# A change to a kernel

A Trainium2 kernel in raw Bass. Each change is traced through the code before it is run; then its result is given, and at the end why.

## The inputs

From the reference program:

~~~python
D_MODEL = 1024
BATCH = 1
SEQ = 256
DEPTH = 2
N_HEADS = 16
HEAD_DIM = D_MODEL // N_HEADS
N_KV_GROUPS = 4
HEADS_PER_GROUP = N_HEADS // N_KV_GROUPS
N_BRANCH = 3
CMP_LEN = 32
CMP_STRIDE = 16
CMP_HIDDEN = 4 * HEAD_DIM
SLC_LEN = 64
SLC_TOP_N = 16
WINDOW = 512
Q_BLOCK = 64
D_FF = 2816
CONV_WIDTH = 3
RMS_EPS = 1e-6
NEG_INF = -1e30
FORCE_SCORE = 1e30
GRID_W = 64
CTX_LEN = 256
N_MIXERS = 3
Q_BLOCK_2 = 128
ROPE_BASE = 10000.0
NORM_EPS = 1e-6
DIFF_DH = 64
DIFF_HEADS = D_MODEL // (2 * DIFF_DH)
GQA_DH = 128
GQA_HEADS = D_MODEL // GQA_DH
GQA_KV_HEADS = max(GQA_HEADS // 4, 1)
GQA_GROUP = GQA_HEADS // GQA_KV_HEADS
GLA_HEADS = 4
GLA_DK = D_MODEL // 2
GLA_DV = D_MODEL
GLA_DK_H = GLA_DK // GLA_HEADS
GLA_DV_H = GLA_DV // GLA_HEADS
GLA_GATE_RANK = 16
GLA_TAU = 16.0
GLA_CHUNK = 64
FFN_HIDDEN = ((8 * D_MODEL // 3 + 255) // 256) * 256
N_A = len(range(0, DEPTH, N_MIXERS))
N_B = len(range(1, DEPTH, N_MIXERS))
N_C = len(range(2, DEPTH, N_MIXERS))
def setup_inputs(seed=0):
    out = dict(first_inputs(seed))
    for name, value in second_inputs(seed + 1).items():
        if name != "x":
            out[name + "_2"] = value
    return out
def setup_inputs(seed=0):
    import zlib
    import numpy as np
    out = dict(_drawn_inputs(seed))
    spreads = {}
    factors = {'ada_b': 2.814,
     'kv_norm_g': 3.07,
     'kv_ada_b': 8.0,
     'cmp_pos': 3.199,
     'ada_b_2': 5.0,
     'norm1_g_2': 8.0,
     'norm2_g_2': 8.0,
     'diff_q_norm_2': 8.0,
     'diff_k_norm_2': 8.0,
     'diff_lambda_q1_2': 64.0,
     'diff_lambda_k1_2': 64.0,
     'diff_lambda_q2_2': 8.0,
     'diff_lambda_k2_2': 8.0,
     'diff_subln_2': 8.0,
     'gqa_q_norm_2': 8.0,
     'gqa_k_norm_2': 8.0}
    for name, (base, spread) in spreads.items():
        noise = np.random.default_rng([zlib.crc32(name.encode()), seed]).standard_normal(out[name].shape)
        drawn = base * np.exp(spread * noise) if base else spread * noise
        out[name] = jnp.asarray(drawn.astype(out[name].dtype))
    for name, factor in factors.items():
        out[name] = (out[name] * factor).astype(out[name].dtype)
    return out
~~~

## The kernel

This version passes the check below. Parts that the changes do not touch are left out, as marked.

~~~python
from contextlib import ExitStack, contextmanager
import concourse.bass as bass
import numpy as np
from concourse import mybir
F32 = mybir.dt.float32
F32R = mybir.dt.float32r
ALU = mybir.AluOpType
ACT = mybir.ActivationFunctionType
AX_X = mybir.AxisListType.X
P = 128
D = 1024
KC = D // P
SEQ = 256
FF = 2816
FC = FF // P
UNIT = 2048
WCOL = UNIT // KC
RING = 3
ADA_RING = 2
EPS = 1e-6
DH = 64
HEADS = 16
GROUPS = 4
R = HEADS // GROUPS
CMP_LEN, CMP_STRIDE = 32, 16
N_CMP = (SEQ - CMP_LEN) // CMP_STRIDE + 1
NB = GROUPS * N_CMP
# ... lines 28 to 32 left out
VEC_UNITS = 4
# ... lines 34 to 42 left out
    def done(self, ins, sem, label=None, by=1):
# ... lines 44 to 48 left out
    def at(self, label):
        return 1 if self.known is None else self.known[label]
def trace(nc, t, io, out, stop):
    ctx = ExitStack()
    with ctx:
        def sb(name, shape, dt=F32):
            return ctx.enter_context(nc.sbuf_tensor(name, shape, dt))
        def sem(name):
            return ctx.enter_context(nc.semaphore(name))
        stage = sb("stage", [P, RING, UNIT])
        w_hi = sb("w_hi", [P, RING, UNIT], F32R)
        w_lo = sb("w_lo", [P, RING, UNIT], F32R)
        ada = sb("ada", [P, ADA_RING, UNIT])
        xs = sb("xs", [P, 4, D])
        h_hi = sb("h_hi", [P, KC * 512], F32R)
        h_lo = sb("h_lo", [P, KC * 512], F32R)
        mid = sb("mid", [P, FC * 512])
        silu_t = sb("silu_t", [P, 2, 512])
        gate_b = sb("gate_b", [P, 2, D])
        diag = sb("diag", [P, 2, 512])
        ident = sb("ident", [P, P])
# ... lines 70 to 77 left out
        w2 = sb("w2", [P, 4, DH])
        gsig = sb("gsig", [P, 2, 48])
        astat = sb("astat", [P, 2, 8, 4])
        bank_all = ctx.enter_context(nc.psum_tensor("bank", [P, 8, 512], F32))
        bank = [bank_all[:, i, :] for i in range(8)]
        norm_s = sb("norm_s", [P, 8, 8])
        q_scale = sb("q_scale", [P, KC])
        w_landed = [sem(f"w_landed{i}") for i in range(RING)]
        ada_landed = [sem(f"ada_landed{i}") for i in range(ADA_RING)]
        hi_done = sem("hi_done")
        lo_done = sem("lo_done")
        w_used = sem("w_used")
        first_landed = [sem(f"first_landed{n}") for n in range(FIRST)]
        cmp_landed = sem("cmp_landed")
        ada_used = sem("ada_used")
        ada_rowed = sem("ada_rowed")
        ada_sum = sem("ada_sum")
        ada_col = sem("ada_col")
        acc_s = sem("acc_s")
# ... lines 97 to 102 stand in the diff
        rows_landed = sem("rows_landed")
        cond_landed = sem("cond_landed")
        x_landed = sem("x_landed")
        late_landed = sem("late_landed")
        tables_landed = sem("tables_landed")
        lam_landed = sem("lam_landed")
        pe_s = sem("pe_s")
        dve_s = sem("dve_s")
        act_s = sem("act_s")
        pool_s = sem("pool_s")
# ... lines 113 to 170 left out
        def ada_src(p):
# ... lines 172 to 176 left out
            if v < 20:
                return io["ada_w"][1], v - 11
# ... lines 179 to 191 stand in the diff
            N["vec"] += nvec + (s["pv"] is not None)
            N["chunk"] += 2 * steps if kind in ("ffn", "conv") else 0
# ... lines 194 to 200 stand in the diff
        half, one = 0.5, 1.0
        add("ffn", io["ffn_w_in"][0, 0], io["ffn_w_out"][0, 0], 256, 5, 0, norm_col(0, 0, 0), norm_col(0, 0, 1), half, 11, 2, 11)
        add("conv", io["a_w_in"][0], io["a_w_out"][0], 256, 2, 3, norm_col(0, 1, 0), norm_col(0, 1, 1), one, 4, 3, 4)
# ... lines 204 to 224 left out
        subs = subs[:stop]
# ... lines 226 to 233 left out
        def for_steps(eng, s, f):
            f(0, None)
            with eng.Fori(1, 3) as i:
                f(0, i)
# ... lines 238 to 270 left out
        def after_kv(s):
            return s["n"] > 0 and subs[s["n"] - 1]["kind"] == "kv"
# ... lines 273 to 324 left out
        def d_max(J, m_=slice(0, 2)):
# ... lines 326 to 360 left out
        def groups(s, tt):
            return ((0, 4), (4, 4)) if tt == 0 and not s["A"] else ((0, 1), (1, 1), (2, 2), (4, 2), (6, 2))
        def group_of(s, k, tt):
            return max(k0 for k0, n in groups(s, tt) if k0 <= k)
# ... lines 365 to 377 left out
        def h_at(buf, s, k, tt, n=1):
# ... lines 379 to 386 left out
        def early_half(s):
            return s is not None and s["kind"] == "diff"
        def dve_lo(s):
            return s["T"] == 256 and not s["A"]
        def tight(s):
            return s["n"] > 0 and s["T"] == 256 and not s["A"]
        def early_upd(prev):
# ... lines 394 to 407 stand in the diff
        at = [KEEP]
# ... lines 409 to 415 left out
        kcT = keep(NB)
# ... lines 417 to 423 left out
        gT = hx2.rearrange("p (h n) -> p h n", h=2)
# ... lines 425 to 474 left out
        def _(sp):
            def load_unit(u, src, k, i=None, per=0, n=None):
                s = u % RING
# ... lines 478 to 484 stand in the diff
                    s = n % ADA_RING
                    if v == subs[7]["v"] and i is None:
                        sp.wait_ge(pe_s, t.at(("ada", "free")))
                    if n < FIRST + ADA_RING and i is None:
                        sp.wait_ge(*ring_free(n - FIRST))
                    else:
                        back = ring_free(n - ADA_RING + (0 if i is None else VEC_UNITS))
                        per = 8 if back[0] is acc_s else VEC_UNITS
                        sp.wait_ge(back[0], back[1] if i is None else back[1] - per + i * per)
                    c0 = j * D if i is None else i * D + j * D
                    a = src[q * 2 * P:(q + 1) * 2 * P, bass.ds(c0, D)].rearrange("(k p) n -> p k n", p=P)
# ... lines 496 to 501 stand in the diff
            sp.dma_start(xs[:, 0:2, :], io["x"][0].rearrange("(t p) d -> p t d", p=P)).then_inc(x_landed, 16)
            for n in range(FIRST):
                src, j = ada_src(n // VEC_UNITS)
                q = n % VEC_UNITS
                a = src[q * 2 * P:(q + 1) * 2 * P, j * D:(j + 1) * D].rearrange("(k p) n -> p k n", p=P)
                sp.dma_start(ada_first[n].rearrange("p (k n) -> p k n", k=2), a).then_inc(first_landed[n], 16)
# ... lines 508 to 514 stand in the diff
                sp.wait_ge(dve_s, t.at((f"s{prev['n']}", "x", 1, 1)))
                sp.wait_ge(pe_s, t.at((f"s{prev['n']}", "gate", 0, 1)))
                sp.wait_ge(ada_sum, rv(prev["v"] + prev["nvec"] - 1) + 1)
                sp.wait_ge(act_s, t.at((f"s{s['n']}", "xss", 1, 1)))
                for q in range(2):
                    for kv in range(2):
                        for dst, c, sem_ in cmp_places(q, kv):
                            src = io["cmp_w1"][kv][q * D + c.start * P:q * D + c.stop * P, :].rearrange("(c p) h -> p c h", p=P)
# ... lines 523 to 548 left out
            for s in subs:
                u = s["u"]
                if s["kind"] == "ffn":
                    first = ada_src(s["v"])
                    later = ada_src(s["v"] + 1) if s["nvec"] > 1 else (None, 0)
                    def block3(k0, i):
# ... lines 555 to 564 stand in the diff
                            if k in k_vec and has_vec(s, i):
                                src, j0 = first if i is None else (later[0], later[1] - 1)
# ... lines 567 to 574 stand in the diff
                elif s["kind"] == "conv":
                    sp.dma_start(w2[:, :, :], io["cmp_w2"].rearrange("k (h p) d -> p (k h) d", p=P)).then_inc(late_landed, 16)
                    sp.dma_start(xs[:, 2:4, :], io["ctx_2"][0].rearrange("(t p) d -> p t d", p=P)).then_inc(late_landed, 16)
# ... lines 578 to 659 left out
                t.done(g.tensor_tensor(dst, h32_pair(k), hi, ALU.subtract), pool_s, (tag, "lo", k, c))
# ... lines 661 to 678 left out
        def _(act):
            a = nc.scalar
            def split(n, i=None, per=0):
                if i is None and n >= n_units:
# ... lines 683 to 689 stand in the diff
            def mid_split(s, j, i=None, first=False):
                T = s["Td"]
                o = s["slots"]
                slot = j % RING
# ... lines 694 to 757 left out
            def affine(s, k):
                tag = f"s{s['n']}"
                act.wait_ge(pe_s, t.at((tag, "tr", 0, k // 4)))
                t.done(a.activation(h32(s, k, 0), xt(s, 0, k), ACT.Identity, scale=modc[:, s["A"], k:k + 1],
                                    bias=modv[:, mv(s, 0), k:k + 1]), act_s, (tag, "h32", k, 0))
            def hi(s, k0, n, tt):
                tag = f"s{s['n']}"
                act.wait_ge(act_s if on_act(s, k0, tt) else dve_s, t.at((tag, "h32", k0 + n - 1, tt)))
                t.done(a.copy(h_group(h_hi, s, k0, n, tt), h32_group(s, k0, n, tt)), act_s, (tag, "hi", k0, tt))
            def hi_turned(s, k0, n):
                tag = f"s{s['n']}"
                act.wait_ge(pe_s, t.at((tag, "tr", 1, 0)))
                for k in range(k0, k0 + n):
                    ins = a.activation(h_at(h_hi, s, k, 1), xt(s, 1, k), ACT.Identity, scale=modc[:, s["A"], k:k + 1],
                                       bias=modv[:, mv(s, 0), k:k + 1])
                t.done(ins, act_s, (tag, "hi", k0, 1))
# ... lines 774 to 794 left out
            def boundary(prev, s):
# ... lines 796 to 831 left out
                for tt in range(n_prev):
                    y_stats(prev, tt)
                    if tt == n_prev - 1 and s["T"] == 512:
                        act.wait_ge(w_used, nu)
                        for k in s["ks"][6:]:
                            hi_pair(s, k, s["cs"][0])
# ... lines 838 to 846 stand in the diff
                    for k0, n in groups(s, 1):
                        if k0 < 4:
# ... lines 849 to 865 left out
            def gate(s, tag, c):
                for h in range(2):
                    act.wait_ge(pe_s, t.at((tag, "gate", c, h)))
                    t.done(a.copy(gate_b[:, c, h * 512:(h + 1) * 512], gate_bank(s, h, c)[:, :]), act_s, (tag, "gateb", c, h))
# ... lines 870 to 890 left out
            def cmp_act(j):
                if j == 0:
                    act.wait_ge(dve_s, t.at("cmp_gin"))
                    t.done(a.activation(hx2, hx3, ACT.Tanh, scale=GELU_SCALE), act_s, "cmp_tanh")
                elif j == 1:
                    act.wait_ge(pe_s, t.at("cmp_turned"))
                    t.done(a.copy(gT, bank[5][:, 0:256].rearrange("p (h n) -> p h n", h=2)), act_s, "cmp_gT")
# ... lines 898 to 904 stand in the diff
                act.wait_ge(dve_s, t.at("q_scale"))
                for n in range(4):
# ... lines 907 to 1097 left out
            for si, s in enumerate(subs):
                tag = f"s{si}"
                if s["A"] == 0:
                    boundary(subs[si - 1] if si else None, s)
                if s["kind"] == "ffn":
# ... lines 1103 to 1109 stand in the diff
                        ci = 0 if i is None else i * 6
                        for q in range(2):
                            if q == 0:
                                act.wait_ge(part_done[0], s["sb"][0] + j + 1 + (0 if i is None else i * 3))
                            else:
                                act.wait_ge(w_used, u + 2 * j + 1 + ci)
                            if c + 2 * j + q >= 2 or i is not None:
# ... lines 1117 to 1128 stand in the diff
                        for q in range(3):
                            split(u + 3 * j + q + 2)
# ... lines 1131 to 1138 left out
                if s["kind"] in ("ffn", "conv"):
                    for k in range(s["Td"] // 256):
                        gate(s, tag, k)
                    if T == 512:
                        mid_split(s, 0)
# ... lines 1144 to 1149 stand in the diff
                        gate(s, tag, 0)
                    if j == 1 and i is None and early_half(nxt):
                        first_half(s, nxt)
                    if j == s["bsteps"] - 1 and i is None and early_half(nxt):
                        act.wait_ge(w_used, s["u"] + s["units"] + j - 1)
                        hi_pair(nxt, nxt["ks"][5], nxt["cs"][0])
                nxt = subs[si + 1] if si + 1 < len(subs) else None
# ... lines 1157 to 1160 left out
        def _(dve):
            v = nc.vector
            def split(n, i=None, per=0):
                if i is None and n >= n_units:
                    return
                s = n % RING
                dve.wait_ge(hi_done, n + 1 + (0 if i is None else i * per))
                v.tensor_tensor(w_lo[:, s, :], stage[:, s, :], w_hi[:, s, :].bitcast(F32), ALU.subtract).then_inc(lo_done, 1)
            def mid_split(s, j, i=None):
                T = s["Td"]
                o = s["slots"]
                slot = j % RING
                c = 2 * j * T if i is None else i * (2 * RING * T) + 2 * j * T
                r = slice(o + slot * 2 * T, o + (slot + 1) * 2 * T)
                dve.wait_ge(mhi_done, s["b"] + j + 1 + (0 if i is None else i * RING))
                v.tensor_tensor(h_lo[:, r], mid[:, bass.ds(c, 2 * T)], h_hi[:, r].bitcast(F32), ALU.subtract).then_inc(mlo_done, 1)
# ... lines 1177 to 1185 left out
                t.done(v.tensor_copy(ada_row[:, :], bank[z][:, :]), dve_s, ("half", vi))
# ... lines 1187 to 1254 left out
            def y_update(s, tt):
# ... lines 1256 to 1274 left out
                for h in range(2):
                    x = xs[:, tt, h * 512:(h + 1) * 512]
                    dve.wait_ge(dve_s, t.at((tag, "upd", tt, h)))
                    if s["post"]:
                        t.done(v.scalar_tensor_tensor(out=x, in0=upd(h), scalar=st(0, tt, 4), in1=x, op0=ALU.mult, op1=ALU.add),
# ... lines 1280 to 1291 stand in the diff
                if tight(s):
                    t.done(v.tensor_scalar(xn(tt)[:, 512:1024], xs[:, tt, 512:1024], st(1, tt, 4), None, ALU.mult), dve_s, (tag, "xnb", tt))
# ... lines 1294 to 1300 stand in the diff
                        dve.wait_ge(pool_s, t.at((tag, "lo", group_of(s, k, 0), 0)))
                    else:
                        dve.wait_ge(pool_s, t.at((src_tag, "lo", group_of(subs[s["n"] - 1], k, 0), 0)))
                        dve.wait_ge(dve_s, t.at(lo_by_dve(subs[s["n"] - 1], k, 1)))
                t.done(v.tensor_scalar(h32(s, k, tt), xt(s, tt, k), modc[:, s["A"], k:k + 1], modv[:, mv(s, 0), k:k + 1], ALU.mult, ALU.add),
                       dve_s, (tag, "h32", k, tt))
            def lo_half(s, k0):
                tag = f"s{s['n']}"
                dve.wait_ge(act_s, t.at((tag, "hi", 6 if k0 else 2, 1)))
                dve.wait_ge(dve_s, t.at((tag, "h32", k0 + 3, 1)))
                t.done(v.tensor_tensor(h_group(h_lo, s, k0, 4, 1), h32_group(s, k0, 4, 1),
                                       h_group(h_hi, s, k0, 4, 1).bitcast(F32), ALU.subtract), dve_s, lo_by_dve(s, k0, 1))
# ... lines 1313 to 1325 left out
                t.done(v.tensor_tensor(dst, h32_pair(k), hi, ALU.subtract), dve_s, (tag, "lo", k, c))
# ... lines 1327 to 1335 left out
            def boundary(prev, s):
# ... lines 1337 to 1367 left out
                else:
# ... lines 1369 to 1374 left out
                    lo_half(s, 0)
                    lo_half(s, 4)
# ... lines 1377 to 1389 stand in the diff
                        lo_half(s, 4)
                        lo_half(s, 0)
                    if s["T"] == 256:
                        split(nu + 1)
            def gate(s, tag, st):
                if st == 0:
                    dve.wait_ge(ada_col, rv(mv(s, 2)) + 1)
                gv = modv[:, mv(s, 2), 8 * st:8 * st + 8]
                if s["post"]:
                    t.done(v.scalar_tensor_tensor(out=modc[:, 2, 8 * st:8 * st + 8], in0=gv, scalar=s["weight"],
                                                  in1=cols[:, s["g_post"]:s["g_post"] + 8], op0=ALU.mult, op1=ALU.mult), dve_s, (tag, "G", st))
# ... lines 1401 to 1652 left out
            for si, s in enumerate(subs):
# ... lines 1654 to 1663 left out
                if s["kind"] == "ffn":
                    def step(j, i=None):
                        split(u + 2 * j + 2, i, 6)
# ... lines 1667 to 1673 stand in the diff
                            dve.wait_ge(silu_done, s["sc"] + 2 * j + q + 1 + k)
                            if q == 0:
                                dve.wait_ge(part_done[1], s["sb"][1] + j + 1 + (0 if i is None else i * 3))
                            else:
                                dve.wait_ge(w_used, u + 2 * j + 2 + k)
                            o = (2 * j + q) * T if i is None else i * (6 * T) + (2 * j + q) * T
                            v.tensor_tensor(mid[:, bass.ds(o, T)], silu_t[:, q, 0:T], bank[up_bank(s, j, i) + 2 + q][:, 0:T], ALU.mult).then_inc(mid_done, 1)
# ... lines 1681 to 1788 left out
        def _(pe):
# ... lines 1790 to 1817 left out
            def acc_sum(vi, z, i=None):
                pe.wait_ge(acc_s, acc_base(vi) + (8 if i is None else i * 8))
                pe.wait_ge(ada_col, rv(vi) + (0 if i is None else i - 1))
                for st in range(streams(vi)):
                    for c in range(KC):
                        if is_late(vi):
                            o = 32 * st + 4 * c
                            ins = m.matmul(bank[z][:, o:o + 4], acc[st][:, c * P:(c + 1) * P], ones[:, 0:4], start=True, stop=True)
                        else:
                            ins = m.transpose(bank[z + 2 * st + c // 4][:, c % 4 * P:(c % 4 + 1) * P], acc[st][:, c * P:(c + 1) * P], ident[:, :])
                ins.then_inc(ada_sum, 1)
# ... lines 1829 to 1876 left out
            def pair_product(s, dst, slot, q, c, first, between=()):
# ... lines 1878 to 1881 left out
                for part in range(2):
                    for k in ks:
# ... lines 1884 to 1892 left out
                        else:
                            if first:
                                pe.wait_ge(lo_s, t.at((tag, "lo", k, c)))
                            ins = m.matmul(out_, wh, h_lo[:, h0:h0 + 256], start=False, stop=(k == ks[-1]))
                    if part == 0:
# ... lines 1898 to 1903 stand in the diff
                    for part in range(2):
                        if c == s["cs"][0]:
                            pe.wait_ge(lo_done, u + part + 1)
                            if part == 1:
                                turn(s, 3)
                        for q in range(2):
                            first = part == 0 and q == 0
# ... lines 1911 to 1914 left out
            def turn(s, tt):
                tag = f"s{s['n']}"
                for h in range(2):
                    pe.wait_ge(*((dve_s if tight(s) else act_s, t.at((tag, "xnb", tt))) if h else (dve_s, t.at((tag, "xn", tt)))))
                    for k in range(4 * h, 4 * h + 4):
                        ins = m.transpose(xt(s, tt, k), xn(tt)[:, k * P:(k + 1) * P], ident[:, :])
                    t.done(ins, pe_s, (tag, "tr", tt, h))
            def gate(s, tag, c):
                if s["post"]:
                    gv = modc[:, 2, 8 * c:8 * c + 8]
                    pe.wait_ge(dve_s, t.at((tag, "G", c)))
                else:
                    gv = modv[:, mv(s, 2), 8 * c:8 * c + 8]
                    pe.wait_ge(ada_col, max(rv(mv(s, 2)), rv(s["v"] + 2) if s["dv"] else 0) + 1)
                for h in range(2):
                    if c:
                        pe.wait_ge(act_s, t.at((tag, "gateb", c - 1, h)))
                    for k in range(4):
                        ins = m.transpose(gate_bank(s, h, c)[:, k * P:(k + 1) * P], gv[:, 4 * h + k:4 * h + k + 1].broadcast_to([P, P]), ident[:, :])
                    t.done(ins, pe_s, (tag, "gate", c, h))
            def down(s, tag, after, after_s):
# ... lines 1936 to 1949 left out
                def products(j, i, tt, kcs=(0, 1), halves=((0, 1),)):
                    slot, ms = (u + j) % RING, j % RING
                    for hs in halves:
                        for kc in kcs:
                            first = i is None and j == 0 and kc == 0
                            last = j == nb - 1 and kc == 1 and i is None
                            r = o + (2 * ms + kc) * T + tt * P
                            passes = ((h_hi, w_hi), (h_hi, w_lo), (h_lo, w_hi))
# ... lines 1958 to 1964 left out
                    return ins
# ... lines 1966 to 1971 stand in the diff
                            pe.wait_ge(mid_done, s["c"] + 2 * nb)
                        if s["kind"] == "conv" and j == 0 and tt == 1:
                            pe.wait_ge(mid_done, s["c"] + 8)
# ... lines 1975 to 2090 left out
            def cmp_second():
                pe.wait_ge(act_s, t.at("cmp_gT"))
# ... lines 2093 to 2099 stand in the diff
                        ins = m.matmul(bank[4][0:N_CMP, g * DH:(g + 1) * DH], gT[:, hc, 64 + g * N_CMP:64 + (g + 1) * N_CMP],
                                       w2[:, 2 + hc, :], start=(hc == 0), stop=(hc == 1))
# ... lines 2102 to 2339 left out
            for si, s in enumerate(subs):
# ... lines 2341 to 2364 left out
                if s["kind"] == "ffn":
                    def block3(j0, i):
                        for j in range(3):
                            first = i is None and j == 0
                            if j < 2 and has_vec(s, i) and not first and not s["dv"]:
                                vec_acc(s["v"], j, i)
                            also = None
                            if after_kv(s) and i is None:
                                kv_tag = f"s{s['n'] - 1}"
                                also = ({(0, 1): (lambda: pe.wait_ge(act_s, t.at((kv_tag, "ev", 5, 0))),)},
                                        {(1, 1): (cmp_turn,)}, {(1, 0): (cmp_second,)})[j]
                            elif s["dv"] and j == 0 and i is not None:
                                also = {(0, 1): (lambda: pe.wait_ge(act_s, t.at("cmp_kept")) if after_kv(s) else None, lambda: acc_sum(s["v"], 4, i))}
                            elif seam_before(s) and i is None and j == 1:
                                also = {(0, 0): (lambda: vec_sum(seam_before(s)[0]),)}
                            elif first and s["nvec"] and not fills(s) and not s["dv"]:
# ... lines 2381 to 2399 stand in the diff
                        pe.wait_ge(ada_col, rv(v0) + 1)
                        gate(s, tag, 0)
# ... lines 2402 to 2418 left out
                if nxt and not second_pairs(nxt):
# ... lines 2420 to 2423 left out
                    if s["late"]:
                        acc_sum(s["v"] + s["late"], pause_bank(nxt))
                    if seam:
# ... lines 2427 to 2433 stand in the diff
         "kv_ada_w", "kv_ada_b", "kv_w", "cmp_pos", "cmp_w1", "cmp_w2", "b_w_in", "b_w_out", "c_2", "ctx_2", "c_ctx_2",
         "ada_w_2", "ada_b_2", "norm1_g_2", "norm2_g_2", "ffn_w_gu_2", "ffn_w_down_2", "diff_w_in_2", "diff_w_out_2",
# ... lines 2436 to 2440 left out
    half = dh // 2
# ... lines 2442 to 2445 left out
def program(nc, shapes, marks):
    io = {n: nc.dram_tensor(f"in_{n}", shapes[n], F32, kind="ExternalInput").ap() for n in NAMES + ["rope64", "rope128"]}
# ... lines 2448 to 2461 left out
~~~

## The check

Each version is built for the chip and then run in the instruction-level simulator with its race detector on. The run must end, and the outputs must be finite and agree with the reference within bounds. A version can fail by a data race, a semaphore race, a deadlock, NaN or inf, wrong values, a read of memory that it has not written, or a refusal by the build. The simulator fills memory that was never written with NaN and refuses most reads of bytes that still belong to an earlier tile.

## Change 1, to the kernel above

~~~diff
--- before.py
+++ after.py
@@ -97,6 +97,8 @@
         acc_red = sem("acc_red")
         part_done = [sem(f"part_done{i}") for i in range(3)]
         silu_done = sem("silu_done")
+        nat_done = sem("nat_done")
+        mid_turned = sem("mid_turned")
         mid_done = sem("mid_done")
         mhi_done = sem("mhi_done")
         mlo_done = sem("mlo_done")
@@ -179,13 +181,17 @@
             return io["ada_w_2"][(v - 20) // 6], (v - 20) % 6
         def norm_col(layer, sub, which):
             return col_at["norm_g"] + ((layer * 3 + sub) * 2 + which) * KC
-        plan = [("prologue",)]
-        N = dict(unit=0, vec=2, chunk=0, bstep=0, silu=0, step=[0, 0, 0])
+        def by_token(s):
+            return s["kind"] == "ffn" and s["T"] == 256
+        loads = []
+        def unit_landed(n):
+            return 16 * sum(loads[n % RING:n + 1:RING])
+        N = dict(unit=0, vec=2, chunk=0, bstep=0, silu=0, nat=0, step=[0, 0, 0])
         def add(kind, w_in, w_out, T, nvec, v0, g_pre, g_post, weight, steps, parts, bsteps, Td=None):
             hb, slots = (2048, 0) if len(subs) in (4, 5, 6) else (0, 0 if (Td or T) == 512 else 2048)
             s = dict(n=len(subs), kind=kind, Td=Td or T, hb=hb, slots=slots, A=1 if len(subs) == 4 else 0, xb=0 if T == 256 and len(subs) not in (3, 4) else 4, cs=(1, 0) if kind == "diff" else (0, 1),
                      ks=[3, 4, 5, 6, 7, 2, 0, 1] if kind == "diff" else list(range(KC)), w_in=w_in, w_out=w_out, T=T, v=N["vec"], nvec=nvec, v0=v0, dv=len(subs) in (0, 1, 2, 4, 6, 8), u=N["unit"], c=N["chunk"],
-                     b=N["bstep"], sc=N["silu"], sb=list(N["step"]), g_pre=g_pre, g_post=g_post, weight=weight,
+                     b=N["bstep"], sc=N["silu"], nat=N["nat"], sb=list(N["step"]), g_pre=g_pre, g_post=g_post, weight=weight,
                      post=g_post is not None, late=4 if nvec == 5 else 1 if kind == "conv" else None, units=steps * parts, bsteps=bsteps,
                      pv=N["vec"] + nvec if len(subs) in (1, 4, 5) else None)
             N["unit"] += steps * parts + bsteps
@@ -194,7 +200,10 @@
             N["bstep"] += bsteps
             if kind == "ffn":
                 N["silu"] += 2 * steps
-            for q in range(parts if kind in ("ffn", "conv") else 0):
+            loads.extend([2 if by_token(s) else 1] * (steps * parts) + [1] * bsteps)
+            if by_token(s):
+                N["nat"] += steps
+            for q in range(1 if by_token(s) else parts if kind in ("ffn", "conv") else 0):
                 N["step"][q] += steps
             subs.append(s)
         subs = []
@@ -394,14 +403,22 @@
             return prev["n"] + 1 < len(subs) and tight(subs[prev["n"] + 1])
         def second_pairs(s):
             return s["T"] == 512 and not early_half(s)
+        def token_bank(s, j, i, tt):
+            if j == 0 and i is None and tt and s["xb"] == 0:
+                return bank[6]
+            return bank[2 * tt + (j in (1, 9))]
+        def turned_bank(j):
+            return bank[1 if j == FC // 2 - 1 else 7]
+        def nat_mid(tt):
+            return silu_t[:, tt, 256:512]
         def up_bank(s, j, i=None):
             return 4 if s["kind"] == "ffn" and s["T"] == 512 and j == 0 and i is None else 0
         def pairs_late(s):
             return s["kind"] == "gqa"
         def on_act(s, k, tt):
-            return tt == 0 and s["T"] == 256 and (s["n"] == 0 or tight(s) and k >= 4)
+            return tt == 0 and s["T"] == 256 and (s["n"] == 0 or tight(s) and (k < 4) == by_token(s))
         def slices(s):
-            return [4, 5, 6, 7, 0, 1, 2, 3] if tight(s) else list(range(KC))
+            return [4, 5, 6, 7, 0, 1, 2, 3] if tight(s) and not by_token(s) else list(range(KC))
         def lo_by_dve(s, k, tt):
             return f"s{s['n']}", "lo", k // 4 * 4, tt
         KEEP = FC * 256
@@ -478,7 +495,11 @@
                 if u >= RING or i is not None:
                     sp.wait_ge(lo_done, u - RING + 1 + (0 if i is None else i * per))
                 dst = stage[:, s, 0:k * (n or UNIT // k)].rearrange("p (k n) -> p k n", k=k)
-                sp.dma_start(dst, src).then_inc(w_landed[s], 16)
+                if type(src) is tuple:
+                    for g, half in enumerate(src):
+                        sp.dma_start(dst[:, :, g * WCOL:(g + 1) * WCOL], half).then_inc(w_landed[s], 16)
+                else:
+                    sp.dma_start(dst, src).then_inc(w_landed[s], 16)
             def load_vec(v, src, j, half, i=None):
                 for q in (2 * half, 2 * half + 1):
                     n = ring_at[v, q]
@@ -496,6 +517,9 @@
                     sp.dma_start(ada[:, s, :].rearrange("p (k n) -> p k n", k=2), a).then_inc(ada_landed[s], 16)
             def col_unit(w, c0):
                 return w[:, bass.ds(c0, WCOL)].rearrange("(k p) n -> p k n", p=P)
+            def pair_unit(w, part, c0):
+                rows = w[part * D // 2:(part + 1) * D // 2, :].rearrange("(k p) n -> p k n", p=P)
+                return rows[:, :, bass.ds(c0, WCOL)], rows[:, :, bass.ds(c0 + FF, WCOL)]
             def row_unit(w, r0):
                 return w[bass.ds(r0, 2 * P), :].rearrange("(k p) n -> p k n", p=P)
             t.marks["cond_rows"] = load_rows(sp, pieces[0:3], cond_landed)
@@ -508,7 +532,7 @@
             for k in range(RING):
                 if k == 2:
                     sp.wait_ge(ada_used, 4)
-                load_unit(k, subs[0]["w_in"][:, k % 2 * FF + k // 2 * WCOL:k % 2 * FF + (k // 2 + 1) * WCOL].rearrange("(k p) n -> p k n", p=P), KC)
+                load_unit(k, pair_unit(subs[0]["w_in"], k % 2, k // 2 * WCOL), KC // 2)
             def load_cmp(prev, s):
                 for n in (ring_at[CMP, 0], ring_at[CMP, 1]):
                     sp.wait_ge(*ring_free(n - ADA_RING))
@@ -555,10 +579,13 @@
                         for k in range(3):
                             c0 = k * WCOL if i is None else i * (3 * WCOL) + k * WCOL
                             c1 = FF + k * WCOL if i is None else i * (3 * WCOL) + (FF + k * WCOL)
-                            if i is not None or u + 2 * k >= RING:
-                                load_unit(u + 2 * k, col_unit(s["w_in"], c0), KC, i, 6)
-                            if i is not None or u + 2 * k + 1 >= RING:
-                                load_unit(u + 2 * k + 1, col_unit(s["w_in"], c1), KC, i, 6)
+                            for part in range(2):
+                                if i is None and u + 2 * k + part < RING:
+                                    continue
+                                if by_token(s):
+                                    load_unit(u + 2 * k + part, pair_unit(s["w_in"], part, c0), KC // 2, i, 6)
+                                else:
+                                    load_unit(u + 2 * k + part, col_unit(s["w_in"], c1 if part else c0), KC, i, 6)
                             if k == 0 and i is None and seam_before(s):
                                 load_vec(seam_before(s)[0], *ada_src(seam_before(s)[0]), 1)
                             k_vec = (1, 2) if (after_kv(s) or seam_before(s)) and i is None else (0, 2) if s["dv"] else (0, 1)
@@ -567,8 +594,11 @@
                                 load_vec(s["v"], src, j0, k_vec.index(k), i)
                     for_steps(sp, s, block3)
                     for k in (9, 10):
-                        load_unit(u + 2 * k, col_unit(s["w_in"], k * WCOL), KC)
-                        load_unit(u + 2 * k + 1, col_unit(s["w_in"], FF + k * WCOL), KC)
+                        for part in range(2):
+                            if by_token(s):
+                                load_unit(u + 2 * k + part, pair_unit(s["w_in"], part, k * WCOL), KC // 2)
+                            else:
+                                load_unit(u + 2 * k + part, col_unit(s["w_in"], part * FF + k * WCOL), KC)
                         if s["nvec"] == 5 and k == 9:
                             load_vec(s["v"] + 3, *ada_src(s["v"] + 3), 0)
                     b_units(s, u + 22)
@@ -683,7 +713,7 @@
                     return
                 s = n % RING
                 k = 0 if i is None else i * per
-                act.wait_ge(w_landed[s], 16 * (n // RING + 1) + (0 if i is None else i * (16 * per // RING)))
+                act.wait_ge(w_landed[s], unit_landed(n) + (0 if i is None else i * (16 * per // RING * loads[n])))
                 if n >= RING or i is not None:
                     act.wait_ge(w_used, n - RING + 1 + k)
                 a.copy(w_hi[:, s, :], stage[:, s, :]).then_inc(hi_done, 1)
@@ -838,9 +868,22 @@
                         split(nu + 1)
                     if tight(s) and tt == 1:
                         act.wait_ge(dve_s, t.at((tag, "A", 0)))
-                        for k in range(4, KC):
-                            affine(s, k)
+                        for k in range(KC):
+                            if on_act(s, k, 0):
+                                affine(s, k)
+                        if by_token(s):
+                            hi(s, 0, 4, 0)
                     x_norm(prev, s, tt)
+                if tight(s) and by_token(s):
+                    hi(s, 4, 4, 0)
+                    for k0, n in groups(s, 1):
+                        if k0 == 4:
+                            split(nu + 1)
+                        if k0 < 4:
+                            hi_turned(s, k0, n)
+                        else:
+                            hi(s, k0, n, 1)
+                    return
                 if tight(s):
                     for k0, n in groups(s, 0):
                         hi(s, k0, n, 0)
@@ -898,7 +941,7 @@
                 else:
                     act.wait_ge(pe_s, t.at("cmp_out"))
                     a.mul(kcT[0:64, :], bank[6][0:64, 0:NB], 0.5)
-                    a.mul(kcT[64:128, :], bank[7][64:128, 0:NB], 0.5)
+                    a.mul(kcT[64:128, :], bank[5][64:128, 0:NB], 0.5)
                     t.done(a.mul(vc[0:N_CMP, :], bank[4][0:N_CMP, 0:GROUPS * DH], 0.5), act_s, "cmp_kept")
             def nsa_act(s, tag):
                 u = s["u"]
@@ -1103,7 +1146,31 @@
                     table(ACT.Silu)
                 u, c = s["u"], s["c"]
                 T = s["T"]
-                if s["kind"] == "ffn":
+                def turned_copy(j, i=None):
+                    act.wait_ge(mid_turned, s["nat"] + j + 1 + (0 if i is None else i * 3))
+                    o = 2 * j * T if i is None else i * (6 * T) + 2 * j * T
+                    a.copy(mid[:, bass.ds(o, 2 * T)], turned_bank(j)).then_inc(mid_done, 2)
+                if by_token(s):
+                    def step(j, i=None):
+                        split(u + 2 * j + 2, i, 6)
+                        if j or i is not None:
+                            turned_copy(j - 1, i)
+                        split(u + 2 * j + 3, i, 6)
+                        for tt in range(2):
+                            if tt == 0:
+                                act.wait_ge(part_done[0], s["sb"][0] + j + 1 + (0 if i is None else i * 3))
+                            else:
+                                act.wait_ge(w_used, u + 2 * j + 2 + (0 if i is None else i * 6))
+                            if j or i is not None:
+                                act.wait_ge(nat_done, 2 * (s["nat"] + j - 1) + tt + 1 + (0 if i is None else i * 6))
+                            a.activation(silu_t[:, tt, 0:T], token_bank(s, j, i, tt)[:, 0:T], ACT.Silu).then_inc(silu_done, 1)
+                        if after_kv(s) and i is None and j < 3:
+                            cmp_act(j)
+                    for_steps(act, s, lambda j0, i: [step(j, i) for j in range(3)])
+                    step(9)
+                    mid_split(s, 0)
+                    step(10)
+                elif s["kind"] == "ffn":
                     def step(j, i=None):
                         per = 6
                         split(u + 2 * j + 2, i, per)
@@ -1117,12 +1184,8 @@
                                 act.wait_ge(mid_done, c + 2 * j + q - 1 + ci)
                             a.activation(silu_t[:, q, 0:T], bank[up_bank(s, j, i) + q][:, 0:T], ACT.Silu).then_inc(silu_done, 1)
                         split(u + 2 * j + 3, i, per)
-                        if after_kv(s) and i is None and j < 3:
-                            cmp_act(j)
                     for_steps(act, s, lambda j0, i: [step(j, i) for j in range(3)])
                     step(9)
-                    if T == 256:
-                        mid_split(s, 0)
                     step(10)
                 elif s["kind"] == "conv":
                     for j in range(4):
@@ -1144,6 +1207,8 @@
                 def turn_over(j, i):
                     if i is not None or j + 1 < s["bsteps"]:
                         mid_split(s, j + 1, i)
+                    if by_token(s) and j == 0 and i is None:
+                        turned_copy(FC // 2 - 1)
                     if i is not None or j + AHEAD < s["bsteps"]:
                         split(s["u"] + s["units"] + j + AHEAD, i, RING)
                     if j == 1 and i is None and s["kind"] in ("nsa", "gqa"):
@@ -1280,12 +1345,12 @@
                                dve_s, (tag, "x", tt, h))
                     else:
                         t.done(v.tensor_tensor(x, upd(h), x, ALU.add), dve_s, (tag, "x", tt, h))
-            def x_norm(s, tt, meanwhile=()):
+            def x_norm(s, tt, meanwhile=(), ahead=1):
                 tag = f"s{s['n']}"
-                for f in meanwhile[0:1]:
+                for f in meanwhile[0:ahead]:
                     f()
                 mean(1, tt, (tag, "xss", tt, 0), (tag, "xmean0", tt))
-                for f in meanwhile[1:]:
+                for f in meanwhile[ahead:]:
                     f()
                 inverse(1, tt, (tag, "xroot", tt), (tag, "rstd", tt))
                 t.done(v.tensor_scalar(xn(tt)[:, 0:512], xs[:, tt, 0:512], st(1, tt, 4), None, ALU.mult), dve_s, (tag, "xn", tt))
@@ -1294,7 +1359,7 @@
             def affine(s, k, tt, src_tag):
                 tag = f"s{s['n']}"
                 dve.wait_ge(pe_s, t.at((src_tag, "tr", tt, k // 4)))
-                if tight(s) and tt == 1 and k < 4:
+                if tight(s) and not by_token(s) and tt == 1 and k < 4:
                     dve.wait_ge(act_s, t.at((tag, "hi", 2, 1)))
                 if s["A"]:
                     if tt:
@@ -1377,13 +1442,23 @@
                     split(nu + 1)
                 for tt in range(n_prev):
                     y_update(prev, tt)
-                    if s["T"] == 256:
+                    if by_token(s) and tt == 1:
+                        x_norm(s, tt, one[4:8], 3)
+                    elif s["T"] == 256:
                         x_norm(s, tt, one[0:4] if tt == 1 else (lambda: None, lambda: upd_second(prev)))
                     else:
                         if tt == 1:
                             split(nu + 1)
                         x_norm(s, tt)
-                if n_prev:
+                if n_prev and by_token(s):
+                    for f in one[8:12]:
+                        f()
+                    lo_half(s, 0)
+                    for f in one[12:16]:
+                        f()
+                    split(nu + 1)
+                    lo_half(s, 4)
+                elif n_prev:
                     for f in one[8:] if s["T"] == 256 else pair:
                         f()
                     if tight(s):
@@ -1667,7 +1742,17 @@
                         split(u + 2 * j + 3, i, 6)
                         if j == 10 and T == 512:
                             gate(s, tag, 1)
-                        for q in range(2):
+                        for tt in range(2 if by_token(s) else 0):
+                            k = 0 if i is None else i * 6
+                            dve.wait_ge(silu_done, s["sc"] + 2 * j + tt + 1 + k)
+                            if tt == 0:
+                                dve.wait_ge(part_done[0], s["sb"][0] + j + 1 + (0 if i is None else i * 3))
+                            else:
+                                dve.wait_ge(w_used, u + 2 * j + 2 + k)
+                            if j or i is not None:
+                                dve.wait_ge(mid_turned, s["nat"] + j + (0 if i is None else i * 3))
+                            v.tensor_tensor(nat_mid(tt), silu_t[:, tt, 0:T], token_bank(s, j, i, tt)[:, T:2 * T], ALU.mult).then_inc(nat_done, 1)
+                        for q in range(0 if by_token(s) else 2):
                             k = 0 if i is None else i * 6
                             if q and j == 10 and T == 512:
                                 mid_split(s, 0)
@@ -1898,6 +1983,67 @@
                         for f in between:
                             f()
                 return ins
+            def token_product(s, dst, slot, part, tt, passes, first, start, stop):
+                tag, T = f"s{s['n']}", s["T"]
+                for n, (lo_, w_) in enumerate(passes):
+                    for kk in range(KC // 2):
+                        k = 4 * part + kk
+                        if first and lo_ and tt and dve_lo(s):
+                            pe.wait_ge(dve_s, t.at(lo_by_dve(s, k, 1)))
+                        elif first and lo_:
+                            pe.wait_ge(pool_s, t.at((tag, "lo", group_of(s, k, tt), tt)))
+                        elif first:
+                            pe.wait_ge(act_s, t.at((tag, "hi", group_of(s, k, tt), tt)))
+                        r = s["hb"] + k * T + tt * P
+                        for m_, wx in enumerate(w_):
+                            ins = m.matmul(dst[:, :], (h_lo if lo_ else h_hi)[:, r:r + P], wx[:, slot, kk * 2 * WCOL:(kk + 1) * 2 * WCOL],
+                                           start=start and n == 0 and kk == 0 and m_ == 0,
+                                           stop=stop and n == len(passes) - 1 and kk == KC // 2 - 1 and m_ == len(w_) - 1)
+                return ins
+            def turn_mid(s, j, i=None):
+                k = 0 if i is None else i * 3
+                pe.wait_ge(nat_done, 2 * (s["nat"] + j + 1) + 2 * k)
+                if j or i is not None:
+                    pe.wait_ge(mid_done, s["c"] + 2 * j + 2 * k)
+                for c in range(2):
+                    for tt in range(2):
+                        o = (2 * c + tt) * P
+                        ins = m.transpose(turned_bank(j)[:, o:o + P], nat_mid(tt)[:, c * P:(c + 1) * P], ident[:, :])
+                ins.then_inc(mid_turned, 1)
+            def token_step(s, j, i, first, also):
+                u = s["u"]
+                hi_pass, lo_pass = (False, (w_hi, w_lo)), (True, (w_hi,))
+                for part in range(2):
+                    n = u + 2 * j + part
+                    k = 0 if i is None else i * 6
+                    if not (first and part):
+                        pe.wait_ge(lo_done, n + 1 + k)
+                    for tt in range(2):
+                        dst = token_bank(s, j, i, tt)
+                        last = {0: j - 1, 1: j - 3, 2: j - 2, 9: j - 2, 10: j - 2}[j]
+                        if part == 0 and (i is not None or last >= 0):
+                            pe.wait_ge(nat_done, 2 * (s["nat"] + last) + tt + 1 + k)
+                        args = (s, dst, n % RING, part, tt)
+                        if first and part == 0 and tt == 0:
+                            token_product(*args, (hi_pass,), True, True, False)
+                            if tight(s):
+                                turn(s, 1)
+                            ins = token_product(*args, (lo_pass,), True, False, False)
+                        elif first and part and tt == 0:
+                            pe.wait_ge(hi_done, n + 1)
+                            token_product(*args, ((False, (w_hi,)), lo_pass), True, False, False)
+                            pe.wait_ge(lo_done, n + 1)
+                            ins = token_product(*args, ((False, (w_lo,)),), True, False, True)
+                        else:
+                            ins = token_product(*args, (hi_pass, lo_pass), first, part == 0, part == 1)
+                        if tt:
+                            ins.then_inc(w_used, 1)
+                        elif part:
+                            ins.then_inc(part_done[0], 1)
+                        if part == 0 and tt == 0 and (j or i is not None):
+                            turn_mid(s, j - 1, i)
+                        for f in (also or {}).get((part, tt), ()):
+                            f()
             def first_step_pairs(s):
                 u = s["u"]
                 for c in s["cs"]:
@@ -1966,6 +2112,8 @@
                 def step(j, i):
                     ready(j, i)
                     for tt in range(n_tiles):
+                        if by_token(s) and i is None and j == 0 and tt == 1:
+                            turn_mid(s, FC // 2 - 1)
                         if s["kind"] == "diff" and j == 0 and tt == 2:
                             pe.wait_ge(act_s, t.at((tag, "o")))
                         if s["kind"] == "ffn" and T == 512 and i is None and j == 0 and tt == 2:
@@ -2093,7 +2241,7 @@
                 pe.wait_ge(late_landed, 32)
                 for half in range(2):
                     for hc in range(2):
-                        m.matmul(bank[6 + half][64 * half:64 * half + 64, 0:NB], w2[:, hc, :], gT[:, hc, 0:NB],
+                        m.matmul(bank[6 - half][64 * half:64 * half + 64, 0:NB], w2[:, hc, :], gT[:, hc, 0:NB],
                                  start=(hc == 0), stop=(hc == 1), tile_position=(0, 64 * half))
                 for g in range(GROUPS):
                     for hc in range(2):
@@ -2381,19 +2529,24 @@
                                 also = {(0, 0): (lambda: vec_acc(s["v"], 0),)}
                             if first and T == 512:
                                 first_step_pairs(s)
+                            elif by_token(s):
+                                token_step(s, j, i, first, also)
                             else:
                                 up_step(j, i, 2, (0, 2), first, also)
                         if has_vec(s, i) and not s["dv"]:
                             vec_sum(s["v"], i)
                     for_steps(pe, s, block3)
                     also = {}
-                    up_step(9, None, 2, (0, 2), False, {(0, 1): (lambda: acc_sum(s["v"] + 2, 4),)} if s["dv"] else None)
-                    if T == 256:
-                        also[1, 0] = (lambda: gate(s, tag, 0),)
+                    also9 = {(0, 1): (lambda: acc_sum(s["v"] + 2, 4),)} if s["dv"] else None
+                    if by_token(s):
+                        token_step(s, 9, None, False, also9)
+                        also[1, 0] = (lambda: pe.wait_ge(mid_done, c + 20), lambda: gate(s, tag, 0))
+                        token_step(s, 10, None, False, also)
                     else:
+                        up_step(9, None, 2, (0, 2), False, also9)
                         also[0, 1] = (lambda: gate(s, tag, 0),)
                         also[1, 0] = (lambda: gate(s, tag, 1),)
-                    up_step(10, None, 2, (0, 2), False, also)
+                        up_step(10, None, 2, (0, 2), False, also)
                 elif s["kind"] == "conv":
                     v0 = s["v"]
                     def early_gate():
@@ -2427,7 +2580,7 @@
                         vec_acc(seam[0], None, z0=4 if nxt["xb"] == 0 else 3, qs=seam[1][1:2])
                     if fills(nxt):
                         vec_acc(nxt["v"], 0)
-                    if not early_half(nxt):
+                    if not early_half(nxt) and not by_token(nxt):
                         turn(nxt, n_tiles - 1)
     return t
 NAMES = ["x", "c", "ada_w", "ada_b", "norm_g", "ffn_w_in", "ffn_w_out", "a_w_in", "a_conv", "a_w_out", "kv_norm_g",
~~~

### Trace

1. The diff, hunk by hunk.
- Semaphores `nat_done` and `mid_turned` are added.
- `by_token`, `loads` and `unit_landed` are added, and `s["nat"]`. `part_done[0]` alone counts the steps of a by_token sub.
- `token_bank`, `turned_bank` and `nat_mid` (`silu_t[:, tt, 256:512]`) are added. `on_act` and `slices` change for by_token.
- Weight loads: `pair_unit` gives two half loads per unit, each adding 16 to `w_landed[s]`. The prologue and ffn loads follow.
- ACT `split` waits for `unit_landed(n)`.
- ACT `boundary` gets a by_token branch.
- The compressed-key output moves from bank 7 to bank 5.
- ACT gets token steps and `turned_copy`, also in `turn_over`.
- DVE `x_norm` gets `ahead`. DVE `affine` drops one wait for by_token. DVE `boundary` is reordered, and its step multiplies by token tile.
- PE gets `token_product`, `turn_mid` and `token_step`. The late `turn` is skipped before a by_token sub.

2. Do the weight landing counts hold? The first three units each have loads 2, so `unit_landed(0)` = 32, and unit 3 in slot 0 gives 64. In the loop, `16 * 6 // 3 * 2` = 64 per trip, and each slot receives two units of 32 per trip. In the last trip (i = 2, j = 2) the units are u+18 and u+19, below u+22, so all are double. `step(10)` splits u+22 outside the loop with loads 1. Two DMAs share one semaphore, for which the Trainium skill warns about partial counts. The wait asks for the full total, and the next load of the slot first waits `lo_done, u - RING + 1`, which follows the earlier full wait. Closed.

3. Do the shapes fit? `dst` is [128, 4, 512]. Each half is [128, 4, 256], and so is `rows[:, :, ds(c0, 256)]`. `wx[:, slot, kk*512:(kk+1)*512]` holds gate columns and then up columns for one k. The output is 512 fp32 columns, exactly one bank. Part 0 covers k 0..3 and part 1 covers k 4..7. Legal.

4. Are the product banks free when restarted? Tile 0 uses banks 0, 1, 0 for j = 0, 1, 2, then 0, 1, 0 again, with step 9 in bank 1 and step 10 in bank 0. `last` gives j-1 for j = 0 (the previous trip's j = 2), -2 for j = 1 (the previous j = 1), 0 for j = 2, 7 for step 9 and 8 for step 10. In trip 1, j = 0, tt = 0 the wait is 2*(nat-1)+1+6 = 2*nat+5, which is step 2's first `nat_done`. Correct. ACT reads columns 0:T and DVE columns T:2T of the same bank, but DVE first waits `silu_done ... 2 * j + tt + 1`, so those two reads are ordered.

5. Does the turned path close? DVE at step J waits for `mid_turned` nat+J before it overwrites `nat_mid`. `turn_mid(-1, i)` waits for `nat_done` 2*nat+6i and `mid_done` c-2+6i. For i = 1 that is c+4, the copies of steps 0 and 1. The ACT copy of step 2 then starts at column 1536-512 = 1024 = 2*2*256. The last turn goes to bank 1. Its `nat_done` wait of 2*(nat+11) covers step 9's readers of that bank. Step 10's gate waits `mid_done, c + 20`, ten copies of two, and ACT issues the tenth near the start of `step(10)` before anything that needs the gate. No cycle there.

6. Does the start of a sub deadlock with `turn(s, 1)` inside step 0? PE needs ACT's `hi(s, 0, 4, 0)`, issued before `x_norm(prev, s, 1)`. DVE makes `xn` and `xnb` without waiting for "tr" of tile 1. PE then turns tile 1, which frees `hi_turned` on ACT and `one[8:12]` on DVE. ACT does `split(nu + 1)` before `hi(4, 2, 1)`. DVE issues `one[12:16]`, `split(nu + 1)`, `lo_half(s, 4)`. Each wait has an earlier producer. The body of `one` is left out, but its old use (0:4 and 8:) matches k order within tile 0 and then tile 1.

7. Are the transposed x slices still held by one reader per bank? For tile 0 ACT now takes k 0..3 and DVE k 4..7, that is one bank each, since `turn` writes each half of k separately and `xt` groups four slices per bank ([128,128] fp32 slices, 512 columns). For tile 1, ACT `hi_turned` reads `xt(s, 1, k)` for k = 0, 1, 2, 3 after only `pe_s` "tr" 1, 0. DVE `affine(s, k, 1)` reads the same `xt(s, 1, k)` for k = 0..3.

8. What orders those two readers? Before the change, `if tight(s) and tt == 1 and k < 4: dve.wait_ge(act_s, ... "hi", 2, 1)` made DVE wait for ACT's last turned slice. The change adds `not by_token(s)`. Subs that are tight and by_token (an ffn of T 256 after another sub, such as the one after conv) lose the wait. What remains for DVE is `pe_s` "tr" 1, 0, the very label ACT waits for. DVE's `x_norm` ends with `xnb`, which comes before the turn of the second half, and does not wait for `hi_turned`. ACT reaches `hi_turned` after `hi(s, 4, 4, 0)`, which waits only for DVE's tile-0 slices, long issued. `lo_half(s, 0)` waits for "hi" 2, 1, but only after all four `affine` calls. So nothing orders the reads.

9. Does a read beside a read matter? The Trainium skill's PSUM page says that two engines on one bank and quadrant at the same time raise `PSUM_COLLISION`, ScalarE read with VectorE read included, whatever the columns. Both engines cover all 128 partitions of that one bank and are released by the same transpose. The old wait covered exactly the k that share a bank with `hi_turned`. For k >= 4 tile 1 is read by DVE alone.

10. Remaining places. `bank[6 - half]` puts the second half in bank 5, after `cmp_gT` has been waited for, so its ACT reader is done, and `kcT` reads bank 5 to match. Bank 7 is thereby free for the turned data. `acc_sum(s["v"], 4, i)` could reach bank 7 if `streams` is 2. That definition is left out and is not used here. For the first step, `token_bank` gives bank 6 for tile 1, which keeps tile 1's x banks untouched until their readers have been waited for through the hi and lo labels.

11. Weighing. Counts, shapes and the turned path close. The one fault found is the removed wait: ACT `hi_turned` and DVE `affine` of tile 1, k 0..3, read one PSUM bank with no order between them, first in the second ffn of T 256. It is released at one event for both engines, so overlap is likely. Doubt remains over whether the check treats two reads as a conflict. The forecast is a PSUM bank conflict.

Verdict before the run: it fails with a data race (chance of passing: 38 in 100).

### Result

The version failed with a data race.

~~~text
PsumBankConflict: PSUM bank conflict (core 0): Activation READ(bank) and the earlier DVE READ(bank) both use PSUM bank 2, partitions 0-31, and nothing orders them: the earlier instruction is DVE instruction #317 and engine Activation is only synchronized with DVE instructions through #312.
Prior Instruction I-5522 : DVE TensorScalarPtr wait:S[pe_s]>=23 out=[dt.float32@mid_set+1408:[[11264, 128], [1, 128]]] in=[dt.float32@bank_set+1408:[[4096, 128], [1, 128]], dt.float32@modc_set+3:[[48, 128], [1, 1]], dt.float32@modv_set+99:[[512, 128], [1, 1]]] op0=AluOpType.mult reverse0=False op1=AluOpType.add reverse1=False apply_transpose=False is_tensor_scalar_addr=False is_scalar_tensor_tensor=False is_tensor_tensor_scan=False negate_second_output=False  update:S[dve_s]++1
Current Instruction I-2101 : ACT Activation wait:S[pe_s]>=23 out=[dt.float32r@h_hi_set+128:[[4096, 128], [1, 128]]] in=[dt.float32@bank_set+1024:[[4096, 128], [1, 128]], dt.float32@modv_set+96:[[512, 128], [1, 1]], dt.float32@modc_set:[[48, 128], [1, 1]], 0] func=ActivationFunctionType.Identity  update:S[act_s]++1
~~~

## Trying a fix

Steps 7 to 9 found it: DVE's affine read at `bank_set+1408` (k 3) and ACT's `hi_turned` read at `bank_set+1024` (k 0) share bank 2, both waiting for `pe_s` 23. The dropped wait for "hi" 2, 1 must return, since `not by_token(s)` alone removed it.

~~~diff
--- before.py
+++ after.py
@@ -1360,5 +1360,5 @@
                 tag = f"s{s['n']}"
                 dve.wait_ge(pe_s, t.at((src_tag, "tr", tt, k // 4)))
-                if tight(s) and not by_token(s) and tt == 1 and k < 4:
+                if tight(s) and tt == 1 and k < 4:
                     dve.wait_ge(act_s, t.at((tag, "hi", 2, 1)))
                 if s["A"]:
~~~

Every DVE read of tile 1's k 0 to 3 now follows ACT's last `hi_turned`, in each tight sub. ACT gets there after `hi(s, 4, 4, 0)`, which needs DVE's tile-0 slices, issued inside the earlier `x_norm`, so no cycle appears. PE's turn needs only `xn` and `xnb`. No count or space changes. The left-out order of `one` and another user of bank 7, such as a two-stream `acc_sum`, could still hide a second fault. Chance of passing: 77 in 100.

The patched version failed with a data race.

~~~text
PsumBankConflict: PSUM bank conflict (core 0): PE WRITE(bank) and the earlier Activation READ(bank) both use PSUM bank 2, partitions 0-31, and nothing orders them: the earlier instruction is Activation instruction #332 and engine PE is only synchronized with Activation instructions through #330. Two engines may not access one 2048-byte PSUM bank within the same 32-partition quadrant at the same time, reads included and whether or not their bytes overlap (here partitions 0-127 on Activation and 0-127 on PE): the bank is one single-ported RAM per partition and the hardware does not arbitrate. On trn2 the NEFF runs to completion and NRT reports TRAINIUM_NC_ERROR_TYPE_PSUM_COLLISION (NRT_EXEC_COMPLETED_WITH_ERR, code 1004), a colliding read can return corrupted data and a colliding Activation or DVE write is mostly dropped; measured for every pairing of a PE write, an Activation read or write and a DVE read or write in one block, clean across quadrants and across banks. Order the two with a semaphore wait, or put them on different banks. (neuron-cc's scheduler fences such pairs, in a pas
~~~

### A second try, on top of the first

The first fault is gone and another one that it hid now shows: PE writes bank 2 after Activation #332 read it, knowing Activation only through #330; the message is cut before the instructions. In the ffn after kv, `xb` is most likely 4, so `token_bank` gives tile 1 of step 0 `bank[2 * tt]`, bank 2. The wait for `(kv_tag, "ev", 5, 0)`, likely ACT's last evacuation of kv products from bank 2, stands under key `(0, 1)`. `up_step` likely took that key between its gate and up products. `token_step` runs `also` after part 0 of tile 1, hence after the first write to bank 2. The rerouting through `token_step` set it off. The wait must precede tile 1: key `(0, 0)`. The other `also` keys touch banks 4 to 6 later.

~~~diff
--- before.py
+++ after.py
@@ -2520,5 +2520,5 @@
                             if after_kv(s) and i is None:
                                 kv_tag = f"s{s['n'] - 1}"
-                                also = ({(0, 1): (lambda: pe.wait_ge(act_s, t.at((kv_tag, "ev", 5, 0))),)},
+                                also = ({(0, 0): (lambda: pe.wait_ge(act_s, t.at((kv_tag, "ev", 5, 0))),)},
                                         {(1, 1): (cmp_turn,)}, {(1, 0): (cmp_second,)})[j]
                             elif s["dv"] and j == 0 and i is not None:
~~~

PE then waits for the kv evacuation after tile 0's part 0 in bank 0 and before its first write to bank 2. The same wait was met a few matmuls later already, so a cycle would need ACT's evacuation to follow tile 1's part 0, which is unlikely. No count changes. The cut message leaves the place inferred, and the second tight ffn, after nsa, or the two-stream use of bank 7 may hide another fault. Chance of passing: 73 in 100.

The patched version passed the check.

Each message went once its wait was in place, and the patch cures both conflicts in the simulator; the patched version was not run on a chip. That the second conflict came from kv's evacuation rested on the left-out `up_step` and evacuation lines, and its `xb` on left-out `add` calls; the pass bears it out. "Touch banks 4 to 6" is also a guess: `gate_bank`, `cmp_turn` and `streams` are unprinted. DVE's overlap with `hi_turned`, and tile 1's first products with kv's evacuation, are given up.

## Why change 1 failed

Two engines may not use one PSUM bank and quadrant unordered, reads included: the Trainium skill's PSUM page says so. Before the change, DVE's wait for ACT's last turned slice protected tile 1's first four slices.

The second fault falls under the same rule, with PE as the writer. A wait placed among products protects only the banks first written after it. When the products are dealt out by token tile, the wait has to move ahead of the earliest product that enters a bank still being read.

A chip would raise an error, and the readers would mostly get wrong data, if the first pair overlapped: the page measures `PSUM_COLLISION` and wrong read data for ScalarE read with VectorE read.

The trace in hindsight. The forecast of a PSUM bank conflict was right, and steps 7 to 9 decided it. Step 6 guesses at the left-out body of `one`, and step 7 rests on the left-out `xt`, whose four slices per bank the printed offsets bear out. Placing the pair in "the second ffn of T 256" rests on left-out `add` lines. Step 8's gloss "an ffn of T 256 after another sub" is too wide, since `tight` also asks for `not s["A"]`. The result settles step 11's doubt whether two reads count as a conflict: they do.

Step 11's "The one fault found" was not the whole. Step 10 says that for the first step `token_bank` gives bank 6 for tile 1, but the code asks for `s["xb"] == 0`; otherwise tile 1 starts in bank 2. Step 4 looked at banks that are restarted, not at their first use after the sub before, and no step asked where the wait for kv's "ev" 5, 0 now falls.

To carry over. When a change drops a wait between ScalarE and VectorE because both only read, check whether their slices share a PSUM bank and quadrant. If they do, two reads released by the same PE increment still need an order. When products are reordered, check that each wait hung between them still comes before the first write to the bank it guards.
